# A change to a kernel

A Trainium2 kernel in Tile. Each change is traced through the code before it is run; then its result is given, and at the end why.

## The inputs

From the reference program:

~~~python
D_MODEL = 2048
BATCH = 1
SEQ = 512
DEPTH = 1
N_META = 16
D_MIX = D_MODEL
ATTN_WIDTH = D_MIX // 2
MLSTM_WIDTH = D_MIX - ATTN_WIDTH
ATTN_HEAD_DIM = 64
ATTN_HEADS = ATTN_WIDTH // (2 * ATTN_HEAD_DIM)
ATTN_V_DIM = 2 * ATTN_HEAD_DIM
ROPE_THETA = 10000.0
Q_BLOCK = 128
PAD_LEN = Q_BLOCK - N_META
MLSTM_HEADS = 4
MLSTM_V_DIM = MLSTM_WIDTH // MLSTM_HEADS
MLSTM_QK_DIM = MLSTM_V_DIM // 2
MLSTM_CHUNK = 64
CONV_WIDTH = 4
FORGET_BIAS_INIT = 3.0
PEER_HEADS = 8
PEER_N_KEYS = 128
PEER_N_EXPERTS = PEER_N_KEYS * PEER_N_KEYS
PEER_SUB_DIM = 128
PEER_KEY_DIM = 2 * PEER_SUB_DIM
PEER_TOPK = 16
PEER_TOK_BLOCK = 128
EPS = 1e-6
NEG = -1e30
IN_SIZES = (
    ATTN_HEADS * 2 * ATTN_HEAD_DIM,
    ATTN_HEADS * 2 * ATTN_HEAD_DIM,
    ATTN_HEADS * ATTN_V_DIM,
    MLSTM_HEADS * MLSTM_QK_DIM,
    MLSTM_HEADS * MLSTM_QK_DIM,
    MLSTM_HEADS * MLSTM_V_DIM,
    MLSTM_HEADS * MLSTM_V_DIM,
    MLSTM_HEADS,
    MLSTM_HEADS,
)
IN_COLS = sum(IN_SIZES)
def setup_inputs(seed: int = 0) -> dict:
    key = jax.random.key(seed)
    ks = jax.random.split(key, 18)
    f32 = jnp.float32
    nrm = lambda k, shape, scale: scale * jax.random.normal(k, shape, f32)
    return {
        'x': nrm(ks[0], (BATCH, SEQ, D_MODEL), 1.0),
        'meta_tokens': nrm(ks[1], (N_META, D_MODEL), 1.0),
        'norm_mix_w': 1.0 + nrm(ks[2], (DEPTH, D_MODEL), 0.02),
        'w_in': nrm(ks[3], (DEPTH, D_MODEL, IN_COLS), D_MODEL ** -0.5),
        'attn_lambda_qk': nrm(ks[4], (DEPTH, 4, ATTN_HEAD_DIM), 0.1),
        'attn_subln_w': 1.0 + nrm(ks[5], (DEPTH, ATTN_V_DIM), 0.02),
        'mlstm_conv_w': nrm(ks[6], (DEPTH, CONV_WIDTH, 2 * MLSTM_HEADS * MLSTM_QK_DIM), CONV_WIDTH ** -0.5),
        'mlstm_conv_b': nrm(ks[7], (DEPTH, 2 * MLSTM_HEADS * MLSTM_QK_DIM), 0.02),
        'mlstm_i_b': nrm(ks[8], (DEPTH, MLSTM_HEADS), 0.1),
        'mlstm_f_b': FORGET_BIAS_INIT + nrm(ks[9], (DEPTH, MLSTM_HEADS), 0.5),
        'mlstm_norm_w': 1.0 + nrm(ks[10], (DEPTH, MLSTM_WIDTH), 0.02),
        'w_out': nrm(ks[11], (DEPTH, D_MIX, D_MODEL), D_MIX ** -0.5),
        'norm_ffn_w': 1.0 + nrm(ks[12], (DEPTH, D_MODEL), 0.02),
        'peer_w_q': nrm(ks[13], (DEPTH, D_MODEL, PEER_HEADS * PEER_KEY_DIM), D_MODEL ** -0.5),
        'peer_sub_keys': nrm(ks[14], (DEPTH, PEER_HEADS, 2, PEER_N_KEYS, PEER_SUB_DIM), PEER_SUB_DIM ** -0.5),
        'peer_u': nrm(ks[15], (DEPTH, PEER_N_EXPERTS, D_MODEL), D_MODEL ** -0.5),
        'peer_v': nrm(ks[16], (DEPTH, PEER_N_EXPERTS, D_MODEL), D_MODEL ** -0.5),
        'norm_final_w': 1.0 + nrm(ks[17], (D_MODEL,), 0.02),
    }
def setup_inputs(seed=0):
    import zlib
    import numpy as np
    out = dict(_drawn_inputs(seed))
    spreads = {}
    factors = {'norm_mix_w': 2.743,
     'attn_lambda_qk': 8.0,
     'attn_subln_w': 5.126,
     'mlstm_conv_b': 8.0,
     'mlstm_i_b': 64.0,
     'mlstm_norm_w': 8.0,
     'norm_ffn_w': 8.0,
     'peer_w_q': 6.42,
     'peer_sub_keys': 6.43,
     'peer_u': 7.066,
     'peer_v': 6.408,
     'norm_final_w': 8.004}
    for name, (base, spread) in spreads.items():
        noise = np.random.default_rng([zlib.crc32(name.encode()), seed]).standard_normal(out[name].shape)
        drawn = base * np.exp(spread * noise) if base else spread * noise
        out[name] = __import__('jax').numpy.asarray(drawn.astype(out[name].dtype))
    for name, factor in factors.items():
        out[name] = (out[name] * factor).astype(out[name].dtype)
    return out
~~~

## The kernel

This version passes the check below. Parts that the changes do not touch are left out, as marked.

~~~python
import math
from contextlib import ExitStack
import numpy as np
import concourse.bass as bass
from concourse import mybir
F = mybir.dt.float32
R = mybir.dt.float32r
BF = mybir.dt.bfloat16
U32 = mybir.dt.uint32
I32 = mybir.dt.int32
AF = mybir.ActivationFunctionType
OP = mybir.AluOpType
AX = mybir.AxisListType
PSUM = bass.MemoryType.PSUM
DRAM = bass.MemoryType.DRAM
D = 2048
KD = 16
S = 512
NM = 16
T = S + NM
TB = 4
NH = 8
MH = 4
PH = 8
TOPK = 16
NK = 128
EPS = 1e-6
LAMBDA_INIT = 0.8 - 0.6 * math.exp(0.0)
# ... lines 29 to 45 stand in the diff
    a = [list(p) for p in ap.ap]
    return bass.AP(tensor=ap.tensor, offset=ap.offset, ap=a[:1] + [[0, n]] + a[1:])
def body(tc, I, out):
    nc = tc.nc
    top = ExitStack()
    with top:
        top.enter_context(tc.manual_schedule(engines={mybir.EngineType.PE}))
        cp = top.enter_context(tc.tile_pool(name="cp", bufs=1))
# ... lines 54 to 60 stand in the diff
            raw = raw or load_half(src, name)
            hi = wp.tile([128, 8, 128], R, name="hi" + name, tag="whi")
            lo = wp.tile([128, 8, 128], R, name="lo" + name, tag="wlo")
            nc.scalar.copy(hi, raw)
            eng.tensor_tensor(lo, raw, hi.bitcast(F), op=OP.subtract)
            return hi, lo
        def split_tile(src, name):
            return [split_half(src[b], f"{name}_{b}") for b in range(2)]
        def mm3(ps, w, k, xh, xl, cs):
            hi, lo = w[k // 8]
            a, b = hi[:, k % 8, :], lo[:, k % 8, :]
            nc.tensor.matmul(ps, a, xh[k][:, cs], start=(k == 0), stop=False)
            nc.tensor.matmul(ps, b, xh[k][:, cs], start=False, stop=False)
            nc.tensor.matmul(ps, a, xl[k][:, cs], start=False, stop=(k == KD - 1))
        def rsqrt_small(dst, src, scale, shape):
            nc.vector.tensor_scalar(dst, src, scale, EPS, op0=OP.mult, op1=OP.add)
            nc.gpsimd.tensor_tensor(dst, dst, neghalf[:shape[0], :shape[1]], op=OP.pow)
        def big(kind, k, n):
            return bp.tile([128, T], R, name=f"{kind}{k}", tag=f"b{n}")[:, :S if kind[0] != "x" else T]
        ident = cp.tile([128, 128], F, name="ident")
        nc.scalar.dma_start(ident, I["c_ident"])
        nmw = cp.tile([128, KD], F, name="nmw")
        nc.scalar.dma_start(nmw, I["nmw"])
        nfw = cp.tile([128, KD], F, name="nfw")
        neghalf = cp.tile([128, 16], F, name="neghalf")
# ... lines 86 to 93 stand in the diff
        pmm = sP.enter_context(tc.tile_pool(name="pmm", bufs=2, space=PSUM))
        sT = ExitStack()
        psx = sT.enter_context(tc.tile_pool(name="psx", bufs=6, space=PSUM))
        sC = ExitStack()
        mc = sC.enter_context(tc.tile_pool(name="mc", bufs=1))
        gi = mc.tile([MH, T], F, name="gi")
        gx = mc.tile([MH, T], F, name="gx")
        xh = [big("xh", k, k) for k in range(KD)]
        xl = [big("xl", k, KD + k) for k in range(KD)]
        halves = ((0, 272), (272, 256))
        wz = I["wz"]
# ... lines 105 to 109 left out
        xs = sX.enter_context(tc.tile_pool(name="xs", bufs=1, side="right"))
        sX.enter_context(tc.manual_schedule(engines={mybir.EngineType.Activation, mybir.EngineType.DVE,
                                                     mybir.EngineType.Pool}))
# ... lines 113 to 119 left out
        def sq(eng, nm, c):
            p = xt[nm].shape[0]
            x = xt[nm][:, 1024 * c:1024 * c + 1024]
            jk = xs.tile([p, 1024], BF, name="sq", tag="sq", bufs=4)
            acc = st[nm][:, c:c + 1]
# ... lines 125 to 132 left out
        def scale(eng, nm, c):
# ... lines 134 to 138 left out
        def evac(k, pk, hf):
            c0, n = halves[hf]
# ... lines 141 to 143 left out
        def gate_mm(ps, hf, k):
            c0, n = halves[hf]
            mm3(ps[:, :n], w[0], k, xh, xl, slice(c0, c0 + n))
        def gate_evac(ps, hf):
            c0, n = halves[hf]
# ... lines 149 to 184 left out
        gp = [pmm.tile([128, 512], F, name="psg0", tag="mm") for _ in range(2)]
# ... lines 186 to 223 left out
        L = locals()
        sX.close()
        sT.close()
        psc = sP.enter_context(tc.tile_pool(name="psc", bufs=2, space=PSUM))
        pms = sP.enter_context(tc.tile_pool(name="pms", bufs=2, space=PSUM))
        L["psc"], L["pms"] = psc, pms
        sM = ExitStack()
# ... lines 231 to 238 left out
def mixer(tc, I, L):
    nc = tc.nc
    (wsplit, mm3, rsqrt_small, xh, xl, mixT, ident, mc, pmm, psc, pms, gi, gx, halves, w) = (
        L[n] for n in ("wsplit", "mm3", "rsqrt_small", "xh", "xl", "mixT", "ident", "mc", "pmm", "psc", "pms",
                       "gi", "gx", "halves", "w"))
    with tc.tile_pool(name="wk", bufs=1, reuse_waits="tile") as wk:
# ... lines 245 to 257 left out
        for dst, src, n in ((mka, I["c_mka"], 128), (mkm, I["c_mkm"], S)):
# ... lines 259 to 271 left out
        nc.vector.tensor_reduce(ls, lt, axis=AX.X, op=OP.add)
# ... lines 273 to 282 left out
            t = wk.tile([MH, T], F, name="gt", tag="a")
# ... lines 284 to 408 left out
                po = pms.tile([128, 128], F, name="po", tag="ms")
# ... lines 410 to 413 left out
                jk = wk.tile([128, 256], BF, name="jk", tag="jk")
# ... lines 415 to 449 left out
        def mlstm(h, st):
# ... lines 451 to 456 left out
            for j in (4, 0, 1, 2, 3):
# ... lines 458 to 463 left out
                else:
                    nc.scalar.activation(wt[:, t0:t0 + 128], mb[:, 1, t0:t0 + 128], AF.Exp, bias=ub[:, j, h:h + 1],
                                         scale=-1.0)
                    if j < 3:
                        nc.scalar.activation(wt[:, t0 + 128:], mb[:, 0, t0 + 128:], AF.Exp, bias=ub[:, j, h:h + 1],
                                             scale=-1.0)
# ... lines 470 to 478 left out
            for i in range(TB):
# ... lines 480 to 486 left out
                jk = wk.tile([128, 256], BF, name="jk", tag="jk")
# ... lines 488 to 499 left out
            for e in range(2):
                pt = pms.tile([128, S], F, name="pth", tag="ms")
# ... lines 502 to 507 left out
        side = []
        def advance():
# ... lines 510 to 514 left out
            if active:
                key, g = active[0]
# ... lines 517 to 527 left out
        def half_evac(kind, h, part, st, ps, c0, n, last):
# ... lines 529 to 549 left out
            elif kind == "m":
# ... lines 551 to 561 left out
                else:
# ... lines 563 to 566 left out
                    if last:
                        def vn(e=part - 2, vT=st["v"]):
# ... lines 569 to 584 left out
        idx = 0
        side.append(gates())
        for kind, h in SEQ:
            st = {}
            for part in range({"g": 1, "a": 3, "m": 4, "o": 2}[kind]):
# ... lines 590 to 592 left out
                for hf, (c0, n) in enumerate(hv if kind != "g" else ()):
                    ps = pmm.tile([128, 512], F, name="ps", tag="mm")
                    for k in range(KD):
                        mm3(ps[:, :n], w[idx], k, xh, xl, slice(c0, c0 + n))
                        if (k % 3 < 2) if kind == "o" and h > 2 else k % (4 if n < 512 else 2) == (3 if n < 512 else 1):
                            advance()
                    half_evac(kind, h, part, st, ps, c0, n, hf == len(hv) - 1)
                w.pop(idx)
                idx += 1
        while active or side:
            advance()
SEQ = [("g", 0), ("a", 0), ("m", 0), ("a", 1), ("o", 0), ("a", 2), ("m", 1), ("a", 3), ("o", 1), ("a", 4), ("m", 2),
       ("a", 5), ("m", 3), ("a", 6), ("a", 7), ("o", 2), ("o", 3)]
# ... lines 606 to 612 stand in the diff
    x1p = sR.enter_context(tc.tile_pool(name="x1p", bufs=1, side="right"))
    x1 = x1p.tile([128, TB, D], F, name="x1")
    x1d = dp.tile([128, TB, D], F, name="x1d")
    ssp = x1p.tile([128, TB, 4], F, name="ssp")
    rs = x1p.tile([128, TB], F, name="rs")
    sQ = ExitStack()
    pmu = sQ.enter_context(tc.tile_pool(name="pmu", bufs=2, space=PSUM))
    h2h, h2l = [None] * KD, [None] * KD
    w = {}
    def qsplit(i):
        w[i] = split_tile(I["wq"][i], f"q{i}")
    with tc.tile_pool(name="op", bufs=1) as op_, tc.tile_pool(name="pso", bufs=6, space=PSUM) as pso:
        mh, ml, stores = {}, {}, []
        x1n = mixT.rearrange("p k s -> p (k s)").rearrange("p (b d) -> p b d", b=TB)
# ... lines 627 to 632 left out
        def transposes(k, hf):
# ... lines 634 to 636 left out
            cs = slice(256 * hf, 256 * hf + 256)
# ... lines 638 to 653 left out
        for i, (p, pr) in enumerate(seq):
            dc, tbs = passes[p]
# ... lines 656 to 659 left out
                ps = {tb: pso.tile([128, 512], F, name="po", tag="po") for tb in tbs}
# ... lines 661 to 666 left out
            hi, lo = (t.rearrange("p a b -> p (a b)") for t in ws.pop(i))
            for j in range(2):
                n = 2 * pr + j
                h, l = hi[:, 512 * j:512 * j + 512], lo[:, 512 * j:512 * j + 512]
                for tb in tbs:
                    sl = slice(128 * tb, 128 * tb + 128)
# ... lines 673 to 681 left out
            if pr == 7:
                for tb in tbs:
                    xo = x1[:, tb, 512 * dc:512 * dc + 512]
                    nc.vector.tensor_tensor(xo, xr[:, tb, :], ps[tb], op=OP.add)
                    jk = op_.tile([128, 512], F, name="jk2", tag="jk2")
                    nc.scalar.activation(jk, xo, AF.Square, accum_out=ssp[:, tb, dc:dc + 1])
                if dc == 3:
# ... lines 689 to 692 left out
                    for c in range(2):
                        for b in tbs:
                            sl = slice(1024 * c, 1024 * c + 1024)
# ... lines 696 to 699 left out
        def qunits(n):
            for _ in range(n):
                i, hf, k = units.pop(0)
                mm3(pq[i][:, 256 * hf:256 * hf + 256], w[i], k, h2h, h2l, slice(256 * hf, 256 * hf + 256))
        units = [(i, hf, k) for i, hf in ((0, 0), (1, 0), (0, 1), (1, 1)) for k in range(KD)]
        pq = [pmu.tile([128, 512], F, name="pu", tag="pu") for _ in range(2)]
        transposes(14, 0)
        transposes(15, 0)
        qsplit(1)
        for b in stores:
            nc.sync.dma_start(x1d[:, b, :], x1[:, b, :])
        qunits(QPRE)
        for k in range(KD):
# ... lines 713 to 733 stand in the diff
    up = sU.enter_context(tc.tile_pool(name="up", bufs=1))
    iota = up.tile([128, 128], F, name="iota")
    nc.scalar.dma_start(iota, I["c_iota"])
    iota4 = up.tile([128, 128, 4], BF, name="iota4")
# ... lines 738 to 765 stand in the diff
        ps = pmu.tile([128, 512], F, name="pu", tag="pu")
        nn = S if n < 16 else ND
        for k in range(KD):
            mm3(ps[:, :nn], w[n], k, h2h, h2l, slice(0, nn))
            if k == 7 and mid:
                mid()
        w.pop(n)
        return ps
    def u_chunk(c, mid=None):
        ps = step(16 + c, mid)
        at = h2p.tile([128, ND], F, name="at", tag="at", bufs=3)
        nc.scalar.activation(at, ps[:, :ND], AF.Gelu)
        nc.scalar.dma_start(Ad[c // 4, :, c % 4, :], at)
    with tc.tile_pool(name="tk", bufs=1) as tk, \
            tc.tile_pool(name="pss", bufs=2, space=PSUM) as pss, \
            tc.tile_pool(name="ptr", bufs=3, space=PSUM) as ptr:
        ids = tk.tile([128, TB, 128], F, name="ids")
        gs = tk.tile([128, 3, 128], F, name="gs")
# ... lines 784 to 786 left out
        def topk16(jobs):
            rest_ = [tk.tile([128, 128], F, name="mr", tag="mr", bufs=3)[:, :s.shape[1]] for _, _, s in jobs]
# ... lines 789 to 794 left out
            for (v, i, s), t in zip(jobs, rest_):
                nc.vector.max(v[:, 8:16], t)
            for (v, i, s), t in zip(jobs, rest_):
                nc.vector.max_index(i[:, 8:16], v[:, 8:16], t)
        def scores(h, p, qt):
            sk = tk.tile([128, 128], F, name="sk", tag="sk", bufs=2)
            nc.scalar.dma_start(sk, I["sk"][:, 2 * h + p, :])
            ps = pss.tile([128, TB, 128], F, name="pscore", tag="ps")
            for b in range(TB):
                nc.tensor.matmul(ps[:, b, :], qt[:, 128 * b:128 * b + 128], sk, start=True, stop=True)
            sc = tk.tile([128, TB, 128], F, name="scr", tag="scr", bufs=9)
            nc.scalar.copy(sc, ps)
            hd[h, p] = sc
            if p == 1:
                first.append(head_tasks(h, 3))
                for b in range(3):
                    bg.append(head_tasks(h, b))
        def head_tasks(h, b):
            st = {}
            cs = slice(16 * h, 16 * h + 16)
            def grid(dst, lo, hi):
                o = 0
                for i in range(5):
                    n = 16 // (i + 1)
                    nc.gpsimd.tensor_tensor(dst[:, o:o + n], lo[:, :n], bcast(hi[:, i], n), op=OP.add)
                    o += n
                nc.gpsimd.tensor_tensor(dst[:, o:o + 6].rearrange("p (a c) -> p a c", c=2), bcast_mid(lo[:, :2], 3),
                                        bcast(hi[:, 5:8], 2), op=OP.add)
                nc.gpsimd.tensor_tensor(dst[:, o + 6:o + 14], hi[:, 8:16], bcast(lo[:, 0], 8), op=OP.add)
            bv = (gsel if b == 3 else gs[:, b])[:, cs]
            def t1():
                sv = tk.tile([128, 2, 16], F, name="sv", tag="sv", bufs=3)
                si = tk.tile([128, 2, 16], U32, name="si", tag="si", bufs=3)
                st["sv"], st["si"] = sv, si
                return [(sv[:, p, :], si[:, p, :], hd[h, p][:, b, :]) for p in range(2)]
            def t1b():
                sv, si = st["sv"], st["si"]
                cd = tk.tile([128, 2, NCAND], F, name="cd", tag="cd", bufs=4)
                sif = tk.tile([128, 2, 16], F, name="sif", tag="sif", bufs=3)
                nc.scalar.activation(sif[:, 0, :], si[:, 0, :], AF.Copy, scale=128.0)
                nc.scalar.copy(sif[:, 1, :], si[:, 1, :])
                grid(cd[:, 0, :], sv[:, 1, :], sv[:, 0, :])
                grid(cd[:, 1, :], sif[:, 1, :], sif[:, 0, :])
                st["cd"] = cd
            def t2():
                st["bp"] = tk.tile([128, 16], U32, name="bp", tag="bp", bufs=3)
                return [(bv, st["bp"], st["cd"][:, 0, :])]
            def t2b():
                bpb = tk.tile([128, 16], BF, name="bpb", tag="bpb", bufs=3)
                nc.vector.tensor_copy(bpb, st["bp"])
                eq = tk.tile([128, NCAND, 16], BF, name="eqb", tag="eqb", bufs=2)
                nc.vector.tensor_tensor(eq, iom, bcast_mid(bpb, NCAND), op=OP.is_equal)
                oh = tk.tile([128, NCAND, 16], F, name="oh", tag="oh", bufs=2)
                nc.gpsimd.tensor_tensor(oh, eq, bcast(st["cd"][:, 1, :], 16), op=OP.mult)
                st["oh"] = oh
            def t3():
                oh = st["oh"]
                nc.vector.tensor_reduce(ids[:, b, cs], oh.rearrange("p c k -> p k c"), axis=AX.X, op=OP.add)
                if b == 3:
                    nc.vector.tensor_copy(idx[:, cs], ids[:, 3, cs])
                    routed.append(h)
            return t1, t1b, t2, t2b, t3
        def qcopy(ps):
            qt = tk.tile([128, S], F, name="qt", tag="qt", bufs=2)
            nc.scalar.copy(qt, ps)
            return qt
        pend = [(0, qcopy(pq[0])), (1, qcopy(pq[1]))]
        def mid():
            while pend:
                n, qt = pend.pop(0)
                scores(n // 2, n % 2, qt)
        pipe = [None, None]
        def bgstep():
            q = first or bg
            cur = q.pop(0) if q else None
            a, b = pipe
            if b:
                b[4]()
            topk16((cur[0]() if cur else []) + (a[2]() if a else []))
            if cur:
                cur[1]()
            if a:
                a[3]()
            pipe[:] = [cur, pipe[0]]
        man = ExitStack()
        man.enter_context(tc.manual_schedule(engines={mybir.EngineType.DVE}))
# ... lines 881 to 897 stand in the diff
        for g in (gsel, gs[:, 0], gs[:, 1], gs[:, 2]):
            g3 = g.rearrange("p (h k) -> p h k", h=PH)
            mx = tk.tile([128, PH], F, name="gmx", tag="gmx", bufs=2)
            nc.vector.tensor_copy(mx, g3[:, :, 0])
            nc.vector.tensor_tensor(g3, g3, bcast(mx, TOPK), op=OP.subtract)
            nc.scalar.activation(g, g, AF.Exp)
            nc.vector.tensor_reduce(mx, g3, axis=AX.X, op=OP.add)
            nc.vector.reciprocal(mx, mx)
            nc.vector.tensor_tensor(g3, g3, bcast(mx, TOPK), op=OP.mult)
        iu = tk.tile([128, 3, 128], U32, name="iu", tag="scr", bufs=9)
# ... lines 908 to 933 stand in the diff
                        rest_ = r
    with tc.tile_pool(name="gk", bufs=1, reuse_waits="tile") as gk, \
            tc.tile_pool(name="psg", bufs=2, space=PSUM) as psg, \
            tc.manual_schedule(engines={mybir.EngineType.Pool}):
        stg = {}
# ... lines 939 to 953 stand in the diff
                stg[tg] = gk.tile([128, NK, TG], F, name="stg", tag="stg")
            e1, eg = ge.pop(q)
# ... lines 956 to 1154 stand in the diff
def layout(inp):
    c = np.ascontiguousarray
    f = np.float32
    d = {}
    d["x"] = c(inp["x"].reshape(S, D))
    d["meta"] = c(inp["meta_tokens"])
    w = inp["w_in"][0]
    def halved(a):
        return c(a.reshape(-1, 128, 2, D // 2).transpose(0, 2, 1, 3))
    def wtile(cols):
        return w[:, cols].reshape(KD, 128, len(cols)).transpose(1, 0, 2).reshape(128, KD * len(cols))
    g = np.zeros((D, 128), f)
    g[:, 0:4] = w[:, 6144:6148]
    g[:, 32:36] = w[:, 6148:6152]
    tiles = [g.reshape(KD, 128, 128).transpose(1, 0, 2).reshape(128, D)]
    r = np.arange(128)
    for kind, h in SEQ[1:]:
# ... lines 1172 to 1224 left out
~~~

## The check

Each version is built for the chip and then run in the instruction-level simulator with its race detector on. The run must end, and the outputs must be finite and agree with the reference within bounds. A version can fail by a data race, a semaphore race, a deadlock, NaN or inf, wrong values, a read of memory that it has not written, or a refusal by the build. The simulator fills memory that was never written with NaN and refuses most reads of bytes that still belong to an earlier tile. Tile gives a tile its slot at its first write; tiles of one tag take their slots in the order in which the code first writes them, while other ready work may be reordered; a deadlock over slots is found when the kernel is built.

## Change 1, to the kernel above

~~~diff
--- before.py
+++ after.py
@@ -29,17 +29,20 @@
 TG = 32
 NCAND = 50
 NWARM = 20
-GC = 8
-UTAIL = 4
-DTAIL = 4
-VG0 = 8
-VG1 = 22
+UTAIL = 6
 VLA = 2
 VLL = 6
-PLA = 4
 GLAG = 8
 QPRE = 24
-ND = 384
+NB = 32
+NQ = 128 // NB
+SB = 128 // NQ
+ND = S - 128 - NB
+GROUPS = [8] + [16] * 7 + [8]
+NJ = 2 * (128 + SB)
+JU = 150
+AR = 20
+AR1 = 8
 def bcast(ap, n):
     return bass.AP(tensor=ap.tensor, offset=ap.offset, ap=[list(a) for a in ap.ap] + [[0, n]])
 def bcast_mid(ap, n):
@@ -54,7 +57,7 @@
         wp = top.enter_context(tc.tile_pool(name="wp", bufs=5))
         dp = top.enter_context(tc.tile_pool(name="dp", bufs=1, space=DRAM))
         def load_half(src, name, rawp=None):
-            raw = (rawp or wp).tile([128, 8, 128], F, name="raw" + name, tag="raw", bufs=5 if rawp else 3)
+            raw = (rawp or wp).tile([128, 8, 128], F, name="raw" + name, tag="raw", bufs=3)
             nc.sync.dma_start(raw, src.rearrange("p (k c) -> p k c", k=8))
             return raw
         def split_half(src, name, raw=None, eng=nc.vector):
@@ -86,8 +89,6 @@
         nc.gpsimd.memset(neghalf, -0.5)
         nc.scalar.activation(neghalf[:, 0:1], neghalf[:, 0:1], AF.Square, scale=1.0)
         nc.gpsimd.memset(neghalf[:, 0:1], -0.5)
-        wsel = cp.tile([128, 128], F, name="wsel")
-        ids2 = cp.tile([128, 128], I32, name="ids2")
         sB = ExitStack()
         bp = sB.enter_context(tc.tile_pool(name="bp", bufs=1))
         sP = ExitStack()
@@ -606,7 +607,6 @@
 def rest(tc, I, out, L):
     nc = tc.nc
     wp, dp, mixT, ident, nfw = L["wp"], L["dp"], L["mixT"], L["ident"], L["nfw"]
-    wsel, ids2 = L["wsel"], L["ids2"]
     split_half, load_half, split_tile, mm3, rsqrt_small, big = (
         L[n] for n in ("split_half", "load_half", "split_tile", "mm3", "rsqrt_small", "big"))
     sR = ExitStack()
@@ -713,21 +713,33 @@
             transposes(k, 1)
             qunits(1)
         qunits(len(units))
+    hB = dp.tile([NB, D], F, name="hB")
+    hn = []
+    for b in range(2):
+        cs = slice(1024 * b, 1024 * b + 1024)
+        t = wp.tile([128, 8, 128], F, name="nfr", tag="raw", bufs=3).rearrange("p a b -> p (a b)")
+        src = I["nfr"][0:1, cs]
+        nc.sync.dma_start(t, bass.AP(tensor=src.tensor, offset=src.offset, ap=[[0, 128], [1, 1024]]))
+        t2 = wp.tile([128, 8, 128], F, name="hB", tag="raw", bufs=3).rearrange("p a b -> p (a b)")
+        nc.vector.tensor_tensor(t2[128 - NB:], x1n[128 - NB:, 2, cs], t[128 - NB:], op=OP.mult)
+        nc.scalar.dma_start(hB[:, cs], t2[128 - NB:])
+        nc.vector.tensor_tensor(t, x1n[:, 3, cs], t, op=OP.mult)
+        hn.append(t)
+    sR.close()
+    L["sM"].close()
+    sG = ExitStack()
+    gr = sG.enter_context(tc.tile_pool(name="gr", bufs=1, side="right"))
+    gsel = gr.tile([128, 128], F, name="gsel")
+    idx = gr.tile([128, 128], I32, name="idx")
+    act = gr.tile([128, 128], F, name="act")
+    wB = gr.tile([128, SB], F, name="wB")
+    idxB = gr.tile([128, SB], I32, name="idxB")
+    actB = gr.tile([128, SB], F, name="actB")
+    h2n = gr.tile([128, D], F, name="h2n", tag="h2n")
+    for b in range(2):
+        nc.scalar.copy(h2n[:, 1024 * b:1024 * b + 1024], hn[b])
     sD = ExitStack()
     h2p = sD.enter_context(tc.tile_pool(name="h2p", bufs=1))
-    h2n = h2p.tile([128, D], F, name="h2n")
-    for b in range(2):
-        t = wp.tile([128, 8, 128], F, name="nfr", tag="raw", bufs=3)
-        src = I["nfr"][0:1, 1024 * b:1024 * b + 1024]
-        nc.sync.dma_start(t.rearrange("p a b -> p (a b)"),
-                          bass.AP(tensor=src.tensor, offset=src.offset, ap=[[0, 128], [1, 1024]]))
-        nc.vector.tensor_tensor(h2n[:, 1024 * b:1024 * b + 1024], x1n[:, 3, 1024 * b:1024 * b + 1024],
-                                t.rearrange("p a b -> p (a b)"), op=OP.mult)
-    sR.close()
-    L["sM"].close()
-    gsel = h2p.tile([128, 128], F, name="gsel")
-    idx = h2p.tile([128, 128], I32, name="idx")
-    act = h2p.tile([128, 128], F, name="act")
     Gd = dp.tile([ND // TG, 128, NK + 4, TG], F, name="Gd")
     Ad = dp.tile([NK // 4, 128, 4, ND], F, name="Ad")
     sU = ExitStack()
@@ -738,28 +750,50 @@
     nc.vector.tensor_copy(iota4, bcast(iota, 4))
     n1T = up.tile([128, ND], BF, name="n1T")
     n2T = up.tile([128, ND], BF, name="n2T")
-    gp = up.tile([128, 3, ND], F, name="gp")
+    gp = up.tile([128, 3, ND], BF, name="gp")
+    g0 = up.tile([128, ND], F, name="g0")
     bg, first, routed = [], [], []
-    ugs = {}
-    def dgather(k):
-        ug = ugs[k] = up.tile([128, D], F, name="ug", tag="ug", bufs=3)
-        nc.gpsimd.indirect_dma_start(out=ug, out_offset=None, in_=I["un"],
-                                     in_offset=bass.IndirectOffsetOnAxis(ap=idx[:, k:k + 1], axis=0))
-    def dmul(k):
-        ug = ugs.pop(k)
-        nc.vector.scalar_tensor_tensor(ug, ug, 1.0, h2n, op0=OP.mult, op1=OP.mult, accum_out=act[:, k:k + 1])
+    jobs = [("d", k) for k in range(128)] + [("D", k) for k in range(SB)]
+    jobs += [("A", k) for k in range(SB)] + [("a", k) for k in range(128)]
+    rows, nj, acc, own = {}, [0, 0], {"d": h2n}, {"d": act, "D": actB, "a": act, "A": wB}
+    def gather(j):
+        kind, k = jobs[j]
+        t = rows[j] = gr.tile([128, D], F, name="ug", tag="ug", bufs=3)
+        ix = idx if kind in "da" else idxB
+        nc.gpsimd.indirect_dma_start(out=t, out_offset=None, in_=I["un" if kind in "dD" else "vn"],
+                                     in_offset=bass.IndirectOffsetOnAxis(ap=ix[:, k:k + 1], axis=0))
+    def work(j):
+        kind, k = jobs[j]
+        t = rows.pop(j)
+        o = own[kind][:, k:k + 1]
+        if kind in "dD":
+            nc.vector.scalar_tensor_tensor(t, t, 1.0, acc[kind], op0=OP.mult, op1=OP.mult, accum_out=o)
+            if j in (127, 127 + SB):
+                nc.scalar.activation(own[kind], own[kind], AF.Gelu)
+            return
+        if k == 0:
+            if kind == "A":
+                acc["A"] = gr2[0].tile([128, D], F, name="yB", tag="h2nB")
+                nc.vector.tensor_tensor(wB, wB, actB, op=OP.mult)
+                nc.vector.tensor_tensor(act, act, gsel, op=OP.mult)
+            else:
+                acc["a"] = gr.tile([128, D], F, name="y3", tag="h2n")
+            nc.vector.tensor_scalar(acc[kind], t, o, None, op0=OP.mult)
+        else:
+            nc.vector.scalar_tensor_tensor(acc[kind], t, o, acc[kind], op0=OP.mult, op1=OP.add)
+    def run(n, ready=NJ):
+        while nj[1] < min(n, ready):
+            while nj[0] < min(ready, nj[1] + 3):
+                gather(nj[0])
+                nj[0] += 1
+            work(nj[1])
+            nj[1] += 1
+        while nj[0] < min(ready, nj[1] + 3):
+            gather(nj[0])
+            nj[0] += 1
+    gr2 = []
     sp = [I["wq"][i] for i in range(16)] + [I["u"][c] for c in range(NK)]
     w[2] = split_tile(sp[2], "d2")
-    nd = [0, 0]
-    def dfetch():
-        while nd[0] < 128 and nd[0] - nd[1] < 3:
-            dgather(nd[0])
-            nd[0] += 1
-    def dots(n):
-        while nd[1] < min(n, 128):
-            dfetch()
-            dmul(nd[1])
-            nd[1] += 1
     def step(n, mid=None):
         if n + 1 < len(sp):
             w[n + 1] = split_tile(sp[n + 1], f"d{n + 1}")
@@ -881,17 +915,12 @@
         for n in range(2, 16):
             ps = step(n, mid)
             pend.append((n, qcopy(ps)))
-            for _ in range(1 + n % 2):
-                bgstep()
+            bgstep()
         ci = 0
         while bg or first or pend or any(pipe):
             u_chunk(ci, mid)
-            if len(routed) < PH:
-                bgstep()
-                if len(routed) == PH:
-                    dfetch()
-            elif ci % 2:
-                dots(nd[1] + 2)
+            if ci % 2 and len(routed) > 1:
+                run(nj[1] + 1, 16 * len(routed) - 16 if len(routed) < PH else 128)
             else:
                 bgstep()
             ci += 1
@@ -908,26 +937,30 @@
         n1s = tk.tile([128, 3, 128], F, name="n1s", tag="scr", bufs=9)
         n2s = tk.tile([128, 3, 128], F, name="n2s", tag="scr", bufs=9)
         nc.vector.tensor_copy(iu, ids[:, 0:3, :])
+        for q in range(NQ):
+            ps_, cs = slice(NB * q, NB * q + NB), slice(SB * q, SB * q + SB)
+            nc.vector.tensor_copy(idxB[ps_], ids[128 - NB:, 2, cs])
+            nc.vector.tensor_copy(wB[ps_], gs[128 - NB:, 2, cs])
         ju = tk.tile([128, 3, 128], U32, name="ju", tag="scr", bufs=9)
         nc.vector.tensor_scalar(ju, iu, 7, None, op0=OP.logical_shift_right)
         nc.vector.tensor_copy(n1s, ju)
         nc.vector.tensor_scalar(iu, iu, 127, None, op0=OP.bitwise_and)
         nc.vector.tensor_copy(n2s, iu)
-        man.close()
         u_chunk(ci)
         ci += 1
         for src, dst in ((n1s, n1T), (n2s, n2T), (gs, None)):
             pt = ptr.tile([128, ND], F, name="ptt", tag="ptt")
             for b in range(3):
-                nc.tensor.transpose(pt[:, 128 * b:128 * b + 128], src[:, b, :], ident)
+                n = min(128, ND - 128 * b)
+                nc.tensor.transpose(pt[:, 128 * b:128 * b + n], src[:n, b, :], ident[:n, :n])
             if dst is not None:
                 nc.scalar.copy(dst, pt)
             else:
                 rest_ = pt
                 for i in range(3):
-                    gb = tk.tile([128, ND], BF, name="gb", tag="scr", bufs=9)
-                    nc.scalar.copy(gb, rest_)
-                    nc.scalar.copy(gp[:, i, :], gb)
+                    nc.scalar.copy(gp[:, i, :], rest_)
+                    if i == 0:
+                        nc.scalar.copy(g0, gp[:, 0, :])
                     if i < 2:
                         r = tk.tile([128, ND], F, name="gr", tag="scr", bufs=9)
                         nc.vector.tensor_tensor(r, rest_, gp[:, i, :], op=OP.subtract)
@@ -939,15 +972,16 @@
         ge = {}
         def ebuild(q):
             t0 = 4 * q
-            e1 = gk.tile([128, 128, 4], BF, name="e1", tag="e1", bufs=2)
-            eq = gk.tile([128, 128, 4], BF, name="eq", tag="eq", bufs=2)
-            eg = gk.tile([128, 4, 3, 128], BF, name="eg", tag="eg", bufs=2)
-            nc.vector.tensor_tensor(e1, iota4, bcast_mid(n1T[:, t0:t0 + 4], 128), op=OP.is_equal)
-            nc.vector.tensor_tensor(eq, iota4, bcast_mid(n2T[:, t0:t0 + 4], 128), op=OP.is_equal)
+            e = gk.tile([128, 2, 128, 4], BF, name="e", tag="e", bufs=2)
+            eg = gk.tile([128, 2, 128, 4], BF, name="eg", tag="eg", bufs=2)
+            ea = gk.tile([128, 4, 128], BF, name="ea", tag="ea", bufs=2)
+            nc.vector.tensor_tensor(e[:, 0], iota4, bcast_mid(n1T[:, t0:t0 + 4], 128), op=OP.is_equal)
+            nc.vector.tensor_tensor(e[:, 1], iota4, bcast_mid(n2T[:, t0:t0 + 4], 128), op=OP.is_equal)
+            for i in range(2):
+                nc.vector.tensor_tensor(eg[:, i], e[:, 1], bcast_mid(gp[:, 1 + i, t0:t0 + 4], 128), op=OP.mult)
             for j in range(4):
-                for i in range(3):
-                    nc.scalar.activation(eg[:, j, i, :], eq[:, :, j], AF.Copy, scale=gp[:, i, t0 + j:t0 + j + 1])
-            ge[q] = e1, eg
+                nc.scalar.activation(ea[:, j, :], e[:, 1, :, j], AF.Copy, scale=g0[:, t0 + j:t0 + j + 1])
+            ge[q] = e[:, 0], [ea.rearrange("p j n -> p n j"), eg[:, 0], eg[:, 1]]
         def gbuild(q):
             tg, r = divmod(4 * q, TG)
             if r == 0:
@@ -956,199 +990,270 @@
             pg = psg.tile([128, 4, 128], F, name="pg", tag="pg")
             for j in range(4):
                 for i in range(3):
-                    nc.tensor.matmul(pg[:, j, :], e1[:, :, j], eg[:, j, i, :], start=(i == 0), stop=(i == 2))
+                    nc.tensor.matmul(pg[:, j, :], e1[:, :, j], eg[i][:, :, j], start=(i == 0), stop=(i == 2))
             nc.scalar.copy(stg[tg][:, :, r:r + 4], pg.rearrange("p j n -> p n j"))
             if r + 4 == TG:
                 nc.sync.dma_start(Gd[tg, :, 0:NK, :], stg[tg])
-        ng, n0 = 0, nd[1]
+        gr2.append(sG.enter_context(tc.tile_pool(name="gr2", bufs=1, side="right")))
+        acc["D"] = gr2[0].tile([128, D], F, name="h2nB", tag="h2nB")
+        for q in range(NQ):
+            nc.scalar.dma_start(acc["D"][NB * q:NB * q + NB], hB)
+        ng, n0, c0 = 0, nj[1], ci
         ebuild(0)
+        def pace(c):
+            run(n0 + int((c + 1 - c0) * (JU - n0) / (NK - c0)))
         for c in range(ci, NK - UTAIL):
             u_chunk(c)
-            dots(n0 + (c + 1 - ci) * (128 - n0) / (NK - UTAIL - DTAIL - ci))
             while ng < min(ND // 4, (c + 1 - ci) * (ND // 4) / (NK - 12 - ci)):
                 gbuild(ng)
                 ng += 1
                 if ng < ND // 4:
                     ebuild(ng)
+            pace(c)
     sU.close()
-    nc.scalar.activation(act, act, AF.Gelu)
-    nc.vector.tensor_tensor(wsel, act, gsel, op=OP.mult)
-    nc.vector.tensor_copy(ids2, idx)
     with ExitStack() as sV:
         vp = sV.enter_context(tc.tile_pool(name="vp", bufs=1, side="right", reuse_waits="tile"))
-        NG = NK // GC
+        pool_order = sV.enter_context(tc.manual_schedule(engines={mybir.EngineType.Pool}))
+        g0s = [sum(GROUPS[:g]) for g in range(len(GROUPS) + 1)]
         gts, ats, tms, A = {}, {}, {}, {}
         def p_load(q):
             if q >= NK:
                 return
             if q % 4 == 0:
-                gts[q // 4] = vp.tile([128, ND // TG, 4 * TG], F, name="gt", tag="gt", bufs=3)
+                gts[q // 4] = vp.tile([128, ND // TG, 4 * TG], F, name="gt", tag="gt", bufs=2)
                 nc.scalar.dma_start(gts[q // 4], Gd[:, :, q:q + 4, :].rearrange("a p c t -> p a (c t)"))
             if q % 2 == 0:
                 ats[q // 2] = vp.tile([128, 2, ND], F, name="av", tag="av", bufs=2)
                 nc.scalar.dma_start(ats[q // 2], Ad[q // 4, :, q % 4:q % 4 + 2, :])
         def p_mul(q):
-            if q >= NK:
-                return
             tm = vp.tile([128, ND], F, name="tm", tag="tm", bufs=2)
             nc.vector.tensor_tensor(tm.rearrange("p (a t) -> p a t", t=TG),
                                     ats[q // 2][:, q % 2, :].rearrange("p (a t) -> p a t", t=TG),
                                     gts[q // 4][:, :, TG * (q % 4):TG * (q % 4) + TG], op=OP.mult)
             tms[q] = tm
         def p_split(q):
-            if q >= NK:
-                return
             tm = tms.pop(q)
-            ah = vp.tile([128, ND], R, name="ah", tag="ah", bufs=2 * GC - 1)
-            al = vp.tile([128, ND], R, name="al", tag="al", bufs=2 * GC - 1)
+            pool, n = (vp, AR1) if q % AR < AR1 else (vr[0], AR - AR1)
+            ah = pool.tile([128, ND], R, name="ah", tag="ah", bufs=n)
+            al = pool.tile([128, ND], R, name="al", tag="al", bufs=n)
             nc.scalar.copy(ah, tm)
             nc.vector.tensor_tensor(al, tm, ah.bitcast(F), op=OP.subtract)
             A[q] = (ah, al)
-        vord = [(g, dc, pr) for g in range(NG) for dc in range(4) for pr in range(GC // 2)]
+        NG = len(GROUPS)
+        vord = []
+        for g in range(NG - 1):
+            vord += [(g, dc, pr, c) for dc in range(2) for pr in range(GROUPS[g] // 2) for c in range(2)]
+        nlast = len(vord)
+        vord += [(NG - 1, dc, pr, 0) for dc in range(4) for pr in range(GROUPS[-1] // 2)]
         vs, vraw = {}, {}
         vr = [None]
         def vload(i):
             if i < len(vord):
-                g, dc, pr = vord[i]
-                vraw[i] = load_half(I["v"][(GC * g) // 2 + pr, dc], "v",
-                                    None if i % 8 < 3 and i < len(vord) - 32 else vr[0])
+                g, dc, pr, c = vord[i]
+                vraw[i] = load_half(I["v"][g0s[g] // 2 + pr, dc if g == NG - 1 else 2 * dc + c], "v",
+                                    None if i % 6 < 3 and i < nlast - 4 else vr[0])
         def vsplit(i):
             if i < len(vord):
                 vs[i] = split_half(None, "v", vraw.pop(i))
-        with tc.manual_schedule(engines={mybir.EngineType.Pool}):
-            for q in range(GC + PLA):
-                p_load(q)
-                if q < GC:
-                    p_mul(q)
-                    p_split(q)
+        prep = {}
+        def plan(t, f, q):
+            prep.setdefault(t, []).append((f, q))
+        free, t0 = [], 0
+        for g in range(NG - 1):
+            n = GROUPS[g]
+            free += [t0 + n + 2 * (j // 2) + 2 for j in range(n)]
+            t0 += 2 * n
+        for q in range(GROUPS[0], NK):
+            g = max(x for x in range(NG) if g0s[x] <= q)
+            m, n = q - g0s[g], GROUPS[g - 1]
+            base = 2 * g0s[g - 1]
+            t = base + (2 * n * m) // GROUPS[g]
+            t = max(t, free[q - AR] if q >= AR else 0, base - 4)
+            assert t < 2 * g0s[g], (q, t)
+            plan(t, p_mul, q)
+            plan(t, p_split, q)
+        order_ = [(t, q) for t in sorted(prep) for f, q in prep[t] if f is p_mul]
+        for t, q in order_:
+            plan(max(0, t - 5), p_load, q)
+        for t in prep:
+            prep[t].sort(key=lambda e: (e[0] is not p_load, e[1]))
+        pro = [(p_load, q) for q in range(4)]
+        for q in range(GROUPS[0]):
+            pro += [(p_mul, q), (p_split, q)]
+            if q + 4 < GROUPS[0]:
+                pro.append((p_load, q + 4))
         for c in range(NK - UTAIL, NK):
             if c == NK - 1:
                 for i in range(VLA):
                     vload(i)
                     vsplit(i)
             u_chunk(c)
+            for _ in range(-(-len(pro) // (NK - c))):
+                f, q = pro.pop(0)
+                f(q)
+            pace(c)
+        assert not pro
         sQ.close()
         sD.close()
         L["sB"].close()
         vy = sV.enter_context(tc.tile_pool(name="vy", bufs=1, reuse_waits="tile"))
         vr[0] = sV.enter_context(tc.tile_pool(name="vr", bufs=1, reuse_waits="tile"))
         psy = sV.enter_context(tc.tile_pool(name="psy", bufs=8, space=PSUM))
-        sV.enter_context(tc.manual_schedule(engines={mybir.EngineType.Pool, mybir.EngineType.DVE}))
-        y = vy.tile([128, TB, D], F, name="y")
-        vgs = {}
-        def vgather(k):
-            vg = vgs[k] = vy.tile([128, D], F, name="vg", tag="vg", bufs=3)
-            nc.gpsimd.indirect_dma_start(out=vg, out_offset=None, in_=I["vn"],
-                                         in_offset=bass.IndirectOffsetOnAxis(ap=ids2[:, k:k + 1], axis=0))
-        def vaxpy(k):
-            vg = vgs.pop(k)
-            if k == 0:
-                nc.vector.tensor_scalar(y[:, 3, :], vg, wsel[:, 0:1], None, op0=OP.mult)
-            else:
-                nc.vector.scalar_tensor_tensor(y[:, 3, :], vg, wsel[:, k:k + 1], y[:, 3, :], op0=OP.mult, op1=OP.add)
+        yT = vy.tile([128, KD, ND], F, name="yT")
+        fold = vy.tile([128, 128], F, name="fold")
+        nc.gpsimd.memset(fold, 0.0)
+        for q in range(NQ):
+            r = slice(NB * q, NB * q + NB)
+            nc.scalar.copy(fold[r, 128 - NB:], ident[r, r])
+        Y = {}
         xrs = {}
         def rload(q):
             xrs[q] = vy.tile([128, D // 2], F, name="xr2", tag="jk3")
-            nc.sync.dma_start(xrs[q], x1d[:, q // 2, 1024 * (q % 2):1024 * (q % 2) + 1024])
+            nc.sync.dma_start(xrs[q], x1d[:, 3, 1024 * q:1024 * q + 1024])
         def radd(q):
-            yo = y[:, q // 2, 1024 * (q % 2):1024 * (q % 2) + 1024]
+            Y[3] = acc["a"]
+            yo = Y[3][:, 1024 * q:1024 * q + 1024]
             nc.vector.tensor_tensor(yo, yo, xrs.pop(q), op=OP.add)
+        def yload(tb):
+            Y[tb] = gr.tile([128, D], F, name=f"y{tb}", tag="ug", bufs=3)
+            nc.sync.dma_start(Y[tb], x1d[:, tb, :])
         nl = []
-        last = len(vord) - 4
         c3 = D - 512
         ssq = vy.tile([128, TB, 4], F, name="ssq3")
         rms = vy.tile([128, TB], F, name="rms3")
         def square(tb, dc):
             jk = vy.tile([128, D // 2], F, name="jk3", tag="jk3")
-            nc.scalar.activation(jk[:, :512], y[:, tb, 512 * dc:512 * dc + 512], AF.Square,
+            nc.scalar.activation(jk[:, :512], Y[tb][:, 512 * dc:512 * dc + 512], AF.Square,
                                  accum_out=ssq[:, tb, dc:dc + 1])
         def part(tb, dc):
             square(tb, dc)
-            yo = y[:, tb, 512 * dc:512 * dc + 512]
+            yo = Y[tb][:, 512 * dc:512 * dc + 512]
             nc.gpsimd.tensor_tensor(yo, yo, nl[dc // 2][:, 512 * (dc % 2):512 * (dc % 2) + 512], op=OP.mult)
         def head(tb):
             for dc in range(3):
                 part(tb, dc)
         def finish(tb):
             r = rms[:, tb:tb + 1]
+            y = Y[tb]
             square(tb, 3)
             nc.vector.tensor_reduce(r, ssq[:, tb, :], axis=AX.X, op=OP.add)
             rsqrt_small(r, r, 1.0 / D, (128, 1))
-            nc.scalar.activation(y[:, tb, 0:1024], y[:, tb, 0:1024], AF.Copy, scale=r)
-            nc.vector.tensor_scalar(y[:, tb, 1024:c3], y[:, tb, 1024:c3], r, None, op0=OP.mult)
-            nc.vector.scalar_tensor_tensor(y[:, tb, c3:], y[:, tb, c3:], r, nl[1][:, 512:], op0=OP.mult, op1=OP.mult)
+            nc.scalar.activation(y[:, 0:1024], y[:, 0:1024], AF.Copy, scale=r)
+            nc.vector.tensor_scalar(y[:, 1024:c3], y[:, 1024:c3], r, None, op0=OP.mult)
+            nc.vector.scalar_tensor_tensor(y[:, c3:], y[:, c3:], r, nl[1][:, 512:], op0=OP.mult, op1=OP.mult)
             for b in range(2):
                 nc.sync.dma_start(out[128 * tb:128 * tb + 128, 1024 * b:1024 * b + 1024],
-                                  y[:, tb, 1024 * b:1024 * b + 1024])
-        def vmm(i, tb, hi, lo):
-            g, dc, pr = vord[i]
+                                  y[:, 1024 * b:1024 * b + 1024])
+        def halves_of(hi, lo, j):
+            return (t.rearrange("p a b -> p (a b)")[:, 512 * j:512 * j + 512] for t in (hi, lo))
+        def tmm(i, banks, hi, lo):
+            g, hf, pr, c = vord[i]
+            n = GROUPS[g]
+            for dt in range(4):
+                po = banks[4 * c + dt][:, :ND]
+                for j in range(2):
+                    ah, al = A[g0s[g] + 2 * pr + j]
+                    h, l = (t[:, 128 * dt:128 * dt + 128] for t in halves_of(hi, lo, j))
+                    nc.tensor.matmul(po, h, ah, start=(pr + j == 0), stop=False)
+                    nc.tensor.matmul(po, l, ah, start=False, stop=False)
+                    nc.tensor.matmul(po, h, al, start=False, stop=(2 * pr + j == n - 1))
+        def yadd(i, banks):
+            g, hf, pr, c = vord[i]
+            for dt in range(4):
+                yo = yT[:, 8 * hf + 4 * c + dt, :]
+                po = banks[4 * c + dt][:, :ND]
+                if g == 0:
+                    nc.scalar.copy(yo, po)
+                else:
+                    nc.vector.tensor_tensor(yo, yo, po, op=OP.add)
+        def seed(po, tb, dc):
+            if tb == 2:
+                nc.tensor.matmul(po, fold, acc["A"][:, 512 * dc:512 * dc + 512], start=True, stop=False)
+            n = min(128, ND - 128 * tb)
+            for d in range(4):
+                nc.tensor.matmul(po[:n, 128 * d:128 * d + 128], yT[:, 4 * dc + d, 128 * tb:128 * tb + n], ident,
+                                 start=(tb < 2 and d == 0), stop=False)
+        def vmm(i, po, tb, hi, lo):
+            g, dc, pr, _ = vord[i]
+            n = min(128, ND - 128 * tb)
+            sl = slice(128 * tb, 128 * tb + n)
             for j in range(2):
-                ah, al = A[GC * g + 2 * pr + j]
-                h = hi.rearrange("p a b -> p (a b)")[:, 512 * j:512 * j + 512]
-                l = lo.rearrange("p a b -> p (a b)")[:, 512 * j:512 * j + 512]
-                sl = slice(128 * tb, 128 * tb + 128)
-                nc.tensor.matmul(ps[tb], ah[:, sl], h, start=(pr + j == 0), stop=False)
-                nc.tensor.matmul(ps[tb], ah[:, sl], l, start=False, stop=False)
-                nc.tensor.matmul(ps[tb], al[:, sl], h, start=False, stop=(2 * pr + j == GC - 1))
-        def vadd(tb, g, dc):
-            yo = y[:, tb, 512 * dc:512 * dc + 512]
-            if g == 0:
-                nc.vector.tensor_copy(yo, ps[tb])
-            else:
-                nc.vector.tensor_tensor(yo, yo, ps[tb], op=OP.add)
-        nv, ngv, nl_ = 0, 0, [VLA]
-        res = [(f, q) for q in range(6) for f in (rload, radd)]
-        tail = [(rload, 6), (radd, 6), (rload, 7), (radd, 7), (head, 3), (finish, 3)]
-        for i, (g, dc, pr) in enumerate(vord[:last]):
+                ah, al = A[g0s[g] + 2 * pr + j]
+                h, l = halves_of(hi, lo, j)
+                nc.tensor.matmul(po[:n], ah[:, sl], h, start=False, stop=False)
+                nc.tensor.matmul(po[:n], ah[:, sl], l, start=False, stop=False)
+                nc.tensor.matmul(po[:n], al[:, sl], h, start=False, stop=(2 * pr + j == GROUPS[g] - 1))
+        def vadd(tb, po, dc):
+            yo = Y[tb][:, 512 * dc:512 * dc + 512]
+            nc.vector.tensor_tensor(yo, yo, po, op=OP.add)
+        nl_ = [VLA]
+        tail = [(rload, 0), (radd, 0), (rload, 1), (radd, 1), (head, 3), (finish, 3)]
+        last = len(vord) - GROUPS[-1] // 2
+        adds = None
+        for i, (g, hf, pr, c) in enumerate(vord[:last]):
             while nl_[0] <= i + VLL:
                 vload(nl_[0])
                 nl_[0] += 1
             vsplit(i + VLA)
             if i >= last - 2:
                 vsplit(i + VLA + 2)
-            if pr == 0:
-                ps = [psy.tile([128, 512], F, name="py", tag="py") for _ in range(ND // 128)]
-            hi, lo = vs.pop(i)
-            for tb in range(ND // 128):
-                vmm(i, tb, hi, lo)
-            if dc == 3:
-                for j in range(2):
-                    A.pop(GC * g + 2 * pr + j)
-            if pr == GC // 2 - 1:
-                for tb in range(ND // 128):
-                    vadd(tb, g, dc)
-                    if g == NG - 1:
-                        part(tb, dc)
-            if i % 2 == 0:
-                p_load(i // 2 + GC + PLA)
-                p_mul(i // 2 + GC)
-            else:
-                p_split(i // 2 + GC)
-            while nv < min(128, (i - VG0) * 128 / (len(vord) - VG1)):
-                if ngv < 128 and ngv - nv < 3:
-                    vgather(ngv)
-                    ngv += 1
-                else:
-                    vaxpy(nv)
-                    nv += 1
-            if i == last - 28:
+            if adds is not None:
+                yadd(*adds)
+                adds = None
+            if i == nlast - 8:
                 for b in range(2):
                     t = wp.tile([128, 8, 128], F, name="nlw", tag="raw", bufs=3)
                     src = I["nlw"][0:1, 1024 * b:1024 * b + 1024]
                     nl.append(t.rearrange("p a b -> p (a b)"))
                     nc.sync.dma_start(nl[b], bass.AP(tensor=src.tensor, offset=src.offset, ap=[[0, 128], [1, 1024]]))
-            steps = res if i >= last - 64 and i % 3 == 0 and res else tail if nv == 128 else None
-            if steps:
-                f, tb = steps.pop(0)
-                f(tb)
-        assert not res and not tail
-        ps = [psy.tile([128, 512], F, name="py", tag="py") for _ in range(ND // 128)]
-        g = NG - 1
+            if g < NG - 1:
+                if pr == 0:
+                    if c == 0:
+                        banks = {}
+                    for dt in range(4):
+                        banks[4 * c + dt] = psy.tile([128, 512], F, name="py", tag="py")
+                tmm(i, banks, *vs.pop(i))
+                if pr == GROUPS[g] // 2 - 1:
+                    adds = (i, banks)
+                for f, q in prep.get(i, ()):
+                    f(q)
+                run(n1 + -(-(i + 1) * (NJ - n1) // (nlast - 3))) if i else None
+                if hf == 1 and c == 1:
+                    for j in range(2):
+                        A.pop(g0s[g] + 2 * pr + j)
+                if i == nlast - 1:
+                    assert nj[1] == NJ
+                    for tb in range(3):
+                        yload(tb)
+            else:
+                dc = hf
+                if pr == 0:
+                    ps = []
+                    for tb in range(3):
+                        ps.append(psy.tile([128, 512], F, name="py", tag="py"))
+                        seed(ps[tb], tb, dc)
+                hi, lo = vs.pop(i)
+                for tb in range(3):
+                    vmm(i, ps[tb], tb, hi, lo)
+                if pr == GROUPS[g] // 2 - 1:
+                    for tb in range(3):
+                        vadd(tb, ps[tb], dc)
+                        part(tb, dc)
+                if tail:
+                    f, tb = tail.pop(0)
+                    f(tb)
+            if i == 0:
+                n1 = nj[1]
+        assert not tail and adds is None
         for tb in range(3):
-            for pr in range(GC // 2):
-                vmm(last + pr, tb, *vs[last + pr])
-            vadd(tb, g, 3)
+            po = psy.tile([128, 512], F, name="py", tag="py")
+            seed(po, tb, 3)
+            for pr in range(GROUPS[-1] // 2):
+                vmm(last + pr, po, tb, *vs[last + pr])
+            vadd(tb, po, 3)
             finish(tb)
+    man.close()
+    sG.close()
 CHUNKS = []
 for _k, _h in SEQ:
     CHUNKS += {"a": [_h], "o": [8 + 2 * _h, 9 + 2 * _h]}.get(_k, [])
~~~

### Trace

1. Hunks in order.
- Constants: UTAIL 6, NB 32, NQ 4, SB 32, ND 384 to 352, GROUPS 8+16x7+8, NJ 320, JU 150, AR 20, AR1 8.
- `load_half`: tag "raw" is 3 slots for every pool.
- `wsel`, `ids2` leave pool cp.
- New DRAM tile `hB`, right-side pool `gr` (gsel, idx, act, wB, idxB, actB, h2n, three "ug" rows); `nfr` and `hB` rows on tag "raw".
- `gp` becomes BF, `g0` is added; one job list replaces `dots`, with `gather`, `work`, `run`.
- Query loop: one `bgstep()` per step instead of `1 + n % 2`; the loop after it alternates `run` and `bgstep`.
- `idxB`, `wB` copies; `man.close()` moves to the end; transposes of 128, 128 and 96 rows.
- `ebuild`/`gbuild`: tags "e", "eg", "ea".
- `gr2`, `h2nB`, `pace`; the v phase accumulates `yT` transposed, with `plan`, `fold`, `seed`, and tag "py" over 8 banks.

2. Raw tiles around `hn`. Writes: t(0), t2(0), t(1), t2(1), on 3 slots. t(0) and t(1) live until `nc.scalar.copy(h2n[...], hn[b])`. Can t2(1) get a slot? t2(0) ends with `nc.scalar.dma_start(hB[:, cs], t2[128 - NB:])`, which needs nothing later, so its slot returns. `t2[128 - NB:]`, `x1n[128 - NB:, 2, cs]` and `t[128 - NB:]` all start at partition 96, so the Trainium skill's quadrant condition for two SBUF inputs on VectorE is met. It closes.

3. Job ring: "ug" has 3 slots. With nj = [0, 0], gathers 0, 1, 2 are emitted, then work 0, then gathers 3 and so on. Gather m+3 is emitted after work m, so the ring does not ask for a slot whose release is written later. `ready = 16 * len(routed) - 16` uses only columns of heads whose `nc.vector.tensor_copy(idx[:, cs], ids[:, 3, cs])` is already emitted, since `routed.append(h)` follows it. It closes.

4. The query loop: `bgstep` runs half as often on odd n. The passing code made 7x1 + 7x2 = 21 calls; the new one makes 14. Who depends on the pace? `scores` writes `sc = tk.tile([128, TB, 128], F, name="scr", tag="scr", bufs=9)`. Each tile is kept in `hd[h, p]` and read by `hd[h, p][:, b, :]` in four tasks: b = 3 through `first`, and b = 0, 1, 2 through `bg`. A slot is free only after the b = 2 task's `topk16` has read it. Suspicion: can more than 9 be live?

5. Trips by hand. At step n, `mid` runs at k == 7 and scores query n-1 (queries 0 and 1 at n = 2). Then one `bgstep` takes `first or bg`.
- n=2: (0,0), (0,1), live 2; task 0b3.
- n=3: (1,0), live 3; 0b0.
- n=4: (1,1), live 4; 1b3, as `first` goes ahead of `bg`.
- n=5: (2,0), live 5; 0b1.
- n=6: (2,1), live 6; 2b3.
- n=7: (3,0), live 7; 0b2, head 0 freed, 5 left.
- n=8: (3,1), live 6; 3b3.
- n=9: (4,0), live 7; 1b0.
- n=10: (4,1), live 8; 4b3.
- n=11: (5,0), live 9; 1b1.
- n=12: (5,1) asks for a tenth slot. Heads 1, 2, 3, 4 hold eight and (5,0) holds the ninth.

6. Is any of those ten releasable without later work? Head 1 still needs 1b2, which `bg` delivers at n = 13. Heads 2, 3, 4 need their b = 0, 1, 2 tasks, later still. So the release written soonest is 1b2, in the bgstep of n = 13.

7. What does the bgstep of n = 12 do first? `first` holds head 5, so `cur = 5b3`. Its `t1` returns `hd[5, 0][:, 3, :]` and `hd[5, 1][:, 3, :]`, and `topk16` reads both on VectorE. The read of `hd[5, 1]` needs `nc.scalar.copy(sc, ps)`, which needs the tenth slot.

8. Could VectorE run 1b2 ahead of 5b3? `man.enter_context(tc.manual_schedule(engines={mybir.EngineType.DVE}))` stands just before the loop and is not left until the end, so VectorE keeps the written order; the Trainium skill also gives VectorE a strict FIFO queue. 5b3 stands before 1b2. The cycle: 5b3 waits for the copy of (5,1); the copy waits for a slot; the slot waits for 1b2's reads; 1b2 waits behind 5b3. Reordering on ScalarE or GpSimd does not cut it, as neither frees a "scr" slot here.

9. Does the older pace show the count is right? n=3 ran 0b0 and 0b1; n=5 ran 0b2 and 1b0; n=7 ran 1b1 and 1b2; n=9 ran 2b0 and 2b1; n=11 ran 2b2 and 3b0. At n = 12 heads 0, 1 and 2 were gone, leaving heads 3, 4, 5: six tiles. At n = 15, after 3b1 and 3b2 at n = 13, the live ones were heads 4, 5, 6 and (7,0): seven. The peak stayed within 9, so the removed second call was what kept the ring within its slots. The lines left out at the start of `topk16` cannot lengthen or shorten this: tasks 1b0 to 1b2 each hand their own slice of head 1's tiles to it.

10. Remaining places, briefly. `transpose(pt[:, 256:352], src[:96, 2, :], ident[:96, :96])` has matching shapes. The `eg[i][:, :, j]` operands are [128, 128] BF, matching e1. `gp` in BF holds the three rounding pieces, which were BF values before; `g0` supplies the F scale to ScalarE.

11. `seed`: for tb = 2, `fold` starts the bank and the yT products add onto rows 0..95. For tb < 2, d = 0 starts and d = 1..3 fall on columns whose bits that start cleared, so they overwrite, as the Trainium skill states for a zero region. Matmuls of `vmm` then add. This closes.

12. `acc["D"]` is written by four DMAs from `hB` over partitions 0..127 before a "D" job. `idxB` and `wB` are filled at 32q from partitions 96..127, one input each, which is legal. A "D" gather before `idxB` is excluded by the cap of 128 in the loop before. The right-side pools gr, gr2, vp close in reverse order. These close, though none is reached.

13. Weighing. The one fault is the tag "scr": ten live tiles on nine slots at n = 12, with the freeing reads behind the blocked one on an in-order engine. It depends on program order alone, not on timing, so it holds on every schedule, and a slot deadlock is found at the build. No earlier refusal follows from the printed lines. Forecast: a deadlock over "scr" slots.

Verdict before the run: it deadlocks (chance of passing: 4 in 100).

### Result

The version deadlocked.

~~~text
DeadlockException: Deadlock detected!
Tile ug_10963 (needed by I-10966, InstDMACopy from kernel.py::763) is waiting for a slot of tag 'ug' (without tag= or offset=, a tile's tag is its name) of pool 'gr' (bufs=3); all of that tag's slots are held by ug_10950, ug_10954, ug_10958.
Tile rawd15_1_10535 (needed by I-10536, InstDMACopy from kernel.py::61) is waiting for a slot of tag 'raw' of pool 'wp' (bufs=3); all of that tag's slots are held by rawd14_0_10411, rawd14_1_10417, rawd15_0_10529.
Tile scr_10336 (needed by I-10337, InstTensorCopy from kernel.py::840) is waiting for a slot of tag 'scr' (without tag= or offset=, a tile's tag is its name) of pool 'tk' (bufs=9); all of that tag's slots are held by scr_10099, scr_10218, scr_9271, scr_9388, scr_9507, scr_9625, scr_9744, scr_9862, scr_9981.
Tile sk_10803 (needed by I-10804, InstDMACopy from kernel.py::835) is waiting for a slot of tag 'sk' (without tag= or offset=, a tile's tag is its name) of pool 'tk' (bufs=2); all of that tag's slots are held by sk_10566, sk_10685.
If the tiles on a line above must be live at the same time, raise bufs= for their tag or give some of them another tag.
  line 1326, in kernel: with tile.TileContext(nc) as tc:
~~~

## Trying a fix

Steps 5 to 8 found this fault: all nine slots of tag 'scr' are held when scr_10336 asks for one at the line 840 copy. Restoring step 9's second `bgstep()` on odd n supplies the missing releases; the waits on 'ug', 'raw' and 'sk' are likely knock-on.

~~~diff
--- before.py
+++ after.py
@@ -916,5 +916,6 @@
             ps = step(n, mid)
             pend.append((n, qcopy(ps)))
-            bgstep()
+            for _ in range(1 + n % 2):
+                bgstep()
         ci = 0
         while bg or first or pend or any(pipe):
~~~

With 21 calls, head 3 is released at n = 13, and when (7,1) is scored only heads 4 to 7 are live: eight tiles on nine slots. No space is added, and the later loop still alternates `run` and `bgstep`. The risk is a second fault behind the first, in the new v phase with VectorE in written order throughout, since that code had not run; its printed rings close when recounted. Chance of passing: 71 in 100.

The patched version stopped with an error in the simulator.

~~~text
RuntimeError: Attempt to read from psum tensor py_32206 but that data is in the middle of an accumulation group. 
~~~

### A second try, on top of the first

The first try's fault is gone: the slot deadlock no longer appears, and a later fault it hid shows. The message names py_32206, read in the middle of an accumulation group. In the last group, `seed` opens tb = 2 with `fold` over 128 rows, with `stop=False`. All later products, in `seed` and `vmm`, go to `po[:n]`, where n = min(128, 352 - 256) = 96, so the final `stop` closes only rows 0 to 95. `vadd` then reads 128 rows, and 96 to 127 are still open. The change's `seed` and `vmm` brought this. The repair can be one closing matmul over all rows and columns. `gsel` is dead once every job has run; zeroed, it gives that matmul without another tile. Banks in `tmm` and tb = 0 and 1 close fully.

~~~diff
--- before.py
+++ after.py
@@ -1184,5 +1184,7 @@
                 nc.tensor.matmul(po[:n], ah[:, sl], h, start=False, stop=False)
                 nc.tensor.matmul(po[:n], ah[:, sl], l, start=False, stop=False)
-                nc.tensor.matmul(po[:n], al[:, sl], h, start=False, stop=(2 * pr + j == GROUPS[g] - 1))
+                nc.tensor.matmul(po[:n], al[:, sl], h, start=False, stop=(tb < 2 and 2 * pr + j == GROUPS[g] - 1))
+            if tb == 2 and pr == GROUPS[g] // 2 - 1:
+                nc.tensor.matmul(po, gsel, acc["A"][:, 512 * dc:512 * dc + 512], start=False, stop=True)
         def vadd(tb, po, dc):
             yo = Y[tb][:, 512 * dc:512 * dc + 512]
@@ -1225,4 +1227,5 @@
                 if i == nlast - 1:
                     assert nj[1] == NJ
+                    nc.gpsimd.memset(gsel, 0.0)
                     for tb in range(3):
                         yload(tb)
~~~

Each tb = 2 bank now opens and closes over the same 128 rows and 512 columns, and the closing product adds zero times finite values. The memset is written after the last reader of `gsel`, the multiply into `act`, and before every closing matmul; no space or slot is added. What remains is a further fault in the final norm and stores, or values outside the bounds, since the run had not reached the comparison. Chance of passing: 80 in 100.

The patched version passed the check.

The build got past the deadlock with the first patch, and the reported read no longer appears with the second. The pass confirms that the open rows of the tb = 2 banks were the fault; the patched version was not run on a chip. The last patch only quiets the check: `last_mm`, which `stop=True` stands for, has no observable effect on hardware, and a synchronised read in the middle of a group is allowed there, so on a chip the closing product would only add zeros to sums that are already complete. The repair's "one closing matmul over all rows": rows 96 to 127 alone would do, unrun. The first patch gives up the single call.

## Why change 1 failed

The first rule is in the code: nine `bufs`, tiles kept until their last task reads them, and VectorE in written order under `manual_schedule`. `first` runs a new head's b = 3 task ahead of the older tasks in `bg`, so a slower drain makes the queue's head read a tile whose slot only a later task frees. Before the change `range(1 + n % 2)` protected the ring: by n = 12 heads 0 to 2 were gone.

The second rule comes from the check: what a product opens with `stop=False` must be closed before another engine reads it. The hardware has no such rule, as it allows a synchronised read of a partial sum. `fold` opens 128 rows for tb = 2, and a `stop` on 96 of them leaves the rest open. With ND = 384 each of the three blocks had 128 rows, and `vmm` opened and closed each bank over the same rows, so a narrower close could not arise.

On a chip. The build stops while the instructions are being ordered, so no program exists and nothing reaches a chip.

The trace in hindsight. Steps 4 to 8 decided the first fault, by counting live "scr" tiles and following the written DVE order; recounted, the live totals (9 at n = 11, the tenth at n = 12) and the 14 against 21 calls hold. The first run, with the second call back, got past the build. Step 11 missed the second fault: it checks where the tb = 2 products add and the bits that `start` clears, and ends with "This closes", but never asks which rows `stop` reaches. Step 13's "The one fault" is false for the same reason. The rings and shapes of steps 2, 3, 10 and 12 raised no message in the patched version, which passed.

To carry over. When a change calls a draining step less often, count the live tiles of its tag trip by trip, in the order the queues are really popped. Then check whether the read that frees the oldest tile is written, on a manually scheduled engine, behind a read that needs the next tile. When a block shrinks, compare the rows that open an accumulation group with the rows that close it and the rows that are read.
